# A change to a kernel

A Trainium2 kernel in raw Bass. Each change is traced through the code before it is run; then its result is given, and at the end why.

## The inputs

From the reference program:

~~~python
D_MODEL = 1024
BATCH = 1
SEQ = 1024
DEPTH = 1
HEAD_DIM = 64
NSA_HEADS = 8
NSA_KV_HEADS = 2
NSA_GROUP = NSA_HEADS // NSA_KV_HEADS
CMP_LEN = 32
CMP_STRIDE = 16
CMP_HIDDEN = 256
SEL_BLOCK = 64
SEL_TOPN = 16
NSA_WINDOW = 512
SEL_QBLK = 64
FORCE_SCORE = 1e4
DIL_PAIRS = ((128, 1), (512, 4), (2048, 16))
N_DIL_GROUPS = 3
DIL_HEADS_PER_GROUP = 4
DIL_HEADS = N_DIL_GROUPS * DIL_HEADS_PER_GROUP
QBLK = 128
NUM_BUCKETS = 32
REL_MAX_DIST = 2048
N_BIAS_HEADS = NSA_HEADS + DIL_HEADS
N_EXPERT_GROUPS = 4
EXPERTS_PER_GROUP = 8
N_EXPERTS = N_EXPERT_GROUPS * EXPERTS_PER_GROUP
TOPK_IN_GROUP = 2
D_EXPERT = 512
MOE_ROW_BLOCK = 256
RMS_EPS = 1e-6
NSA_Q_W = NSA_HEADS * HEAD_DIM
NSA_KV_W = 3 * 2 * NSA_KV_HEADS * HEAD_DIM
NSA_GATE_W = 3 * NSA_HEADS
DIL_QKV_W = 3 * DIL_HEADS * HEAD_DIM
MERGE_W = 2 * D_MODEL
IN_W = NSA_Q_W + NSA_KV_W + NSA_GATE_W + DIL_QKV_W + MERGE_W
NSA_OUT_W = NSA_HEADS * HEAD_DIM
DIL_OUT_W = DIL_HEADS_PER_GROUP * HEAD_DIM
def setup_inputs(seed: int = 0) -> dict:
    key = jax.random.key(seed)
    ks = jax.random.split(key, 24)
    def nrm(k, shape, s):
        return jax.random.normal(k, shape, jnp.float32) * s
    return {
        "x": nrm(ks[0], (BATCH, SEQ, D_MODEL), 1.0),
        "c": nrm(ks[1], (BATCH, D_MODEL), 1.0),
        "rel_bias": nrm(ks[2], (NUM_BUCKETS, N_BIAS_HEADS), 0.2),
        "ada_w": nrm(ks[3], (DEPTH, D_MODEL, 6 * D_MODEL), D_MODEL ** -0.5),
        "ada_b": nrm(ks[4], (DEPTH, 6 * D_MODEL), 0.01),
        "norm1": 1.0 + nrm(ks[5], (DEPTH, D_MODEL), 0.02),
        "norm2": 1.0 + nrm(ks[6], (DEPTH, D_MODEL), 0.02),
        "w_in": nrm(ks[7], (DEPTH, D_MODEL, IN_W), D_MODEL ** -0.5),
        "cmp_pos": nrm(ks[8], (DEPTH, 2, CMP_LEN, HEAD_DIM), 0.1),
        "cmp_w1": nrm(ks[9], (DEPTH, 2, CMP_LEN * HEAD_DIM, CMP_HIDDEN), (CMP_LEN * HEAD_DIM) ** -0.5),
        "cmp_w2": nrm(ks[10], (DEPTH, 2, CMP_HIDDEN, HEAD_DIM), CMP_HIDDEN ** -0.5),
        "w_up_nsa": nrm(ks[11], (DEPTH, NSA_OUT_W, D_MODEL), NSA_OUT_W ** -0.5),
        "w_up_dil": nrm(ks[12], (DEPTH, DIL_OUT_W, D_MODEL), DIL_OUT_W ** -0.5),
        "w_o": nrm(ks[13], (DEPTH, D_MODEL, D_MODEL), D_MODEL ** -0.5),
        "router_wg": nrm(ks[14], (DEPTH, D_MODEL, N_EXPERT_GROUPS), D_MODEL ** -0.5),
        "router_bg": nrm(ks[15], (DEPTH, N_EXPERT_GROUPS), 0.01),
        "router_we": nrm(ks[16], (DEPTH, D_MODEL, N_EXPERTS), D_MODEL ** -0.5),
        "router_be": nrm(ks[17], (DEPTH, N_EXPERTS), 0.01),
        "exp_w1": nrm(ks[18], (DEPTH, N_EXPERTS, D_MODEL, D_EXPERT), D_MODEL ** -0.5),
        "exp_w3": nrm(ks[19], (DEPTH, N_EXPERTS, D_MODEL, D_EXPERT), D_MODEL ** -0.5),
        "exp_w2": nrm(ks[20], (DEPTH, N_EXPERTS, D_EXPERT, D_MODEL), D_EXPERT ** -0.5),
        "norm_f": 1.0 + nrm(ks[21], (D_MODEL,), 0.02),
    }
def setup_inputs(seed=0):
    import zlib
    import numpy as np
    out = dict(_drawn_inputs(seed))
    spreads = {}
    factors = {'norm1': 2.962,
     'router_bg': 60.8,
     'router_be': 13.49,
     'norm_f': 7.519,
     'norm2': 2.945,
     'cmp_pos': 3.398}
    for name, (base, spread) in spreads.items():
        noise = np.random.default_rng([zlib.crc32(name.encode()), seed]).standard_normal(out[name].shape)
        drawn = base * np.exp(spread * noise) if base else spread * noise
        out[name] = __import__('jax').numpy.asarray(drawn.astype(out[name].dtype))
    for name, factor in factors.items():
        out[name] = (out[name] * factor).astype(out[name].dtype)
    return out
~~~

## The kernel

This version passes the check below. Parts that the changes do not touch are left out, as marked.

~~~python
from contextlib import ExitStack
import numpy as np
import concourse.bass as bass
from concourse import mybir
ALU = mybir.AluOpType
ACT = mybir.ActivationFunctionType
F32 = mybir.dt.float32
I32 = mybir.dt.int32
U32 = mybir.dt.uint32
AX = mybir.AxisListType.X
P = 128
BANK = 512
D = 1024
KD = D // P
S = 1024
NT = S // P
DH = 64
NSA_H, NSA_KV = 8, 2
DIL_G, DIL_H = 3, 4
HEADS = NSA_H + DIL_G * DIL_H
BUCKETS = 32
# ... lines 22 to 29 left out
KE = DE // P
# ... lines 31 to 52 left out
BIASW = _at
K_ID, K_TRI, K_ONE, K_E32, K_M128, K_G4, K_BLK, K_TOK = 0, 128, 256, 384, 416, 424, 428, 476
# ... lines 55 to 60 left out
def shape_constants():
# ... lines 62 to 85 left out
    rows = np.concatenate([
# ... lines 87 to 94 left out
    onehot = (np.arange(BUCKETS + 1)[:, None] == rows[None, :]).astype(np.float32)
# ... lines 96 to 98 left out
        self.sem, self.n = sem, 0
# ... lines 100 to 105 left out
class Core:
    def __init__(self, nc, ctx, args):
        self.nc, self.ctx, self.stage, self.stage_sems = nc, ctx, ctx, []
# ... lines 109 to 112 left out
        self.psum = ctx.enter_context(nc.psum_tensor("psum", [P, 8, BANK], F32))
        self.const = self.sbuf(ctx, "const", [P, K_W])
        self.ident = self.const[:, K_ID:K_ID + P]
        self.vecT = self.sbuf(ctx, "vecT", [P, 104])
        self.cond = self.sbuf(ctx, "cond", [P, KD])
        self.mod = self.sbuf(ctx, "mod", [P, MODS])
        self.modA = self.sbuf(ctx, "modA", [P, 2, KD])
        dram = lambda name, shape, dt=F32: nc.dram_tensor(name, shape, dt).ap()
        self.d_bias = dram("d_bias", (HEADS, BIASW))
# ... lines 122 to 127 left out
        self.d_xn = dram("d_xn", (S, D))
        self.d_sum = dram("d_sum", (S, D))
    def sbuf(self, ctx, name, shape, dt=F32):
        return ctx.enter_context(self.nc.sbuf_tensor("sb_" + name, shape, dt))
    def sem(self, name):
        sem = self.stage.enter_context(self.nc.semaphore(name))
        self.stage_sems.append(sem.num)
        return sem
    def block(self, mem):
        mem.callback(self.clear_semaphores, tuple(self.stage_sems))
        self.stage_sems.clear()
        return mem.enter_context(self.nc.Block())
    def clear_semaphores(self, numbers):
        with self.nc.Block() as block:
            @block.gpsimd
            def _(pool):
                first = min(numbers)
                while first <= max(numbers):
                    last = first
                    while last + 1 in numbers:
                        last += 1
                    pool.sem_clear(range(first, last + 1))
# ... lines 150 to 249 stand in the diff
                dve.tensor_scalar(var[:, two], ss[:, two], 1.0 / D, EPS, ALU.mult, ALU.add).then_inc(s_var, 1)
                dve.wait_ge(s_std, i + 1)
                dve.reciprocal(rstd[:, two], std[:, two]).then_inc(s_rstd, 1)
# ... lines 253 to 275 stand in the diff
        def _(pe):
# ... lines 277 to 291 stand in the diff
                if i >= 2:
# ... lines 293 to 300 stand in the diff
    (C_KV + 2 * P, 2 * P, R_SK, 1, 1.0),
    (C_DIL, P, R_DQ, 3, SCALE),
    (C_DIL + DILW, P, R_DK, 3, 1.0),
)
RV = 2 * P + 3 * NSA_H
def dilated_tokens(group, slot):
    if group == 0:
        return lambda h: h[:, slot * P:(slot + 1) * P]
    if group == 1:
        r, b = divmod(slot, 2)
        return lambda h: h[:, 512 * b + r:512 * b + r + 509:4]
    return lambda h: h[:, slot:slot + 8 * (P - 1) + 1:8]
def spread_bias(eng, k, s_tab):
    rows = lambda seg, head, start, dims: bass.AP(k.d_bias.tensor, head * BIASW + SEG[seg][0] + start, dims)
    n = 0
    for dst, seg, head, heads, w in ((k.d_sel, "sel", 0, NSA_H, S), (k.d_win, "win", 0, NSA_H, WIN_TILES * P),
                                     (k.d_dtab[0], "d0", 8, DIL_H, 2 * P), (k.d_dtab[1], "d1", 12, DIL_H, 2 * P),
                                     (k.d_dtab[2][:, :, 0:P], "d2", 16, DIL_H, P)):
        eng.dma_start(dst, rows(seg, head, P - 1, [[BIASW, heads], [-1, P], [1, w]])).then_inc(s_tab, 16)
        n += 16
    for h in range(NSA_H):
        eng.dma_start(k.d_cmp[h].rearrange("(a b) v -> b a v", a=8)[:, :, 0:119],
                      rows("cmp", h, 7, [[126, 16], [-1, 8], [1, 119]])).then_inc(s_tab, 16)
        n += 16
    return n
def stage_projections(k, hT, vS, vD, gates, w1c, w2c, kc, vc, spare, ahead):
    nc = k.nc
# ... lines 328 to 334 stand in the diff
        graw = ahead.graw
# ... lines 336 to 342 stand in the diff
        s_h0, s_h1, s_eva, s_evd, s_v, s_va, s_vd = (k.sem("b_" + n) for n in (
            "half0_ps", "half1_ps", "half0_out", "half1_out", "v_ps", "v_act", "v_dve"))
        s_kT = k.s_kT
        s_zero, s_blk, s_hid, s_gelu, s_o, s_out, s_table = (k.sem("b_cmp_" + n) for n in (
            "zero", "blocks", "hidden", "gelu", "out_ps", "out", "tables"))
        w_in = k.w_in[0].rearrange("(k p) n -> p k n", p=P)
        pairs_before = [sum(r[3] for r in RUNS[:i]) for i in range(len(RUNS))]
        npairs = sum(r[3] for r in RUNS)
        vjobs = [(s, t) for s in range(4) for t in range(NT)]
        OUT_AT = 6
        block = k.block(mem)
# ... lines 354 to 360 stand in the diff
                        sp.dma_start(wq[s], w_in[:, :, bass.ds(i * (2 * P) + (col + gap * s), P)]
                                     ).then_inc(s_w[s], 16)
            for s in range(2):
                sp.wait_ge(s_store[s], 16 * (npairs + 1))
            sp.wait_ge(s_hid, 4)
            for br, row in ((0, R_SK), (1, R_WK)):
                for x in range(2):
                    sp.dma_start(ahead.keys[DH * x:DH * (x + 1), br, :, :],
                                 k.d_qk[row:row + P, :].rearrange("(h d) t -> d h t", d=DH)).then_inc(ahead.s_keys, 16)
            for i in range(NSA_H // 2):
                sp.dma_start(spare[:, i, :], k.d_qk[R_Q + P * i:R_Q + P * (i + 1), :]).then_inc(ahead.s_q[i], 16)
# ... lines 372 to 374 left out
            ahead.load_bias(sp, k, 0)
            sp.wait_ge(s_out, 3)
        @block.gpsimd
        def _(pool):
            tables = spread_bias(pool, k, s_tab)
            pool.memset(vS[:, :, :, DH:DH + 1], 1.0).then_inc(s_ones, 1)
            pool.memset(vD[:, :, :, :, DH:DH + 1], 1.0).then_inc(s_ones, 1)
# ... lines 382 to 385 left out
            for kv in range(2):
                pool.wait_ge(s_store[kv], 16 * (pairs_before[1] + 2))
                src = k.d_qk[R_CK + P * kv:R_CK + P * (kv + 1), :].rearrange("(h d) t -> d h t", d=DH)
                pool.dma_start(kT2[0:DH, kv], src).then_inc(s_kT, 16)
                pool.dma_start(kT2[DH:P, kv, :, 0:S - 1], src[:, :, 1:S]).then_inc(s_kT, 16)
            pool.wait_ge(s_kT, 64)
            for kv in range(2):
                for lp in range(LP):
# ... lines 394 to 396 left out
                    pool.tensor_scalar(dst, src, k.vecT[:, col:col + 1], None, ALU.add).then_inc(s_blk, 1)
# ... lines 398 to 401 left out
        def _(act):
            act.sem_inc(s_eva, 2)
            for s in range(2):
                act.sem_inc(s_store[s], 16)
            for run, (col, gap, row, n, scale) in enumerate(RUNS):
                if run == 1:
                    act.dma_start(wva[:, :, 0:P], w_in[:, :, C_SELV:C_SELV + P]).then_inc(s_wv[0], 16)
                    act.dma_start(wva[:, :, P:RV], w_in[:, :, C_WINV:C_GATE + 3 * NSA_H]).then_inc(s_wv[0], 16)
                    for g in range(DIL_G):
                        c0 = C_DIL + 2 * DILW + 256 * g
                        act.dma_start(wvd[:, g], w_in[:, :, c0:c0 + 256]).then_inc(s_wv[g + 1], 16)
# ... lines 413 to 416 left out
                with act.Fori(0, n) as i:
                    g = i + pairs_before[run]
                    for s in range(2):
                        act.wait_ge(s_h0, 2 * g + (s + 1))
                        act.wait_ge(s_store[s], 16 * g + 16)
                        act.activation(stage[s][:, 0, :], k.psum[:, 2 * s, :], ACT.Copy, scale=scale
                                       ).then_inc(s_eva, 1)
                        act.wait_ge(s_eva, 2 * g + (s + 3))
                        act.wait_ge(s_evd, 2 * g + (s + 3))
# ... lines 426 to 443 left out
        def _(dve):
            dve.sem_inc(s_evd, 2)
            for run, (col, gap, row, n, scale) in enumerate(RUNS):
                with dve.Fori(0, n) as i:
                    g = i + pairs_before[run]
                    for s in range(2):
                        dve.wait_ge(s_h1, 2 * g + (s + 3))
                        dve.wait_ge(s_store[s], 16 * g + 16)
                        dve.tensor_scalar(stage[s][:, 1, :], k.psum[:, 2 * s + 1, :], scale, None, ALU.mult
                                          ).then_inc(s_evd, 1)
            for n, (s, t) in enumerate(vjobs):
                if n == OUT_AT:
                    dve.wait_ge(s_zero, 3)
                    dve.wait_ge(s_o, 1)
                    for x in range(2):
                        dve.tensor_copy(kc[DH * x:DH * (x + 1), x, :], k.psum[0:DH, 0, 0:NSA_KV * NC]).then_inc(s_out, 1)
                    dve.wait_ge(s_o, 2)
                    dve.tensor_copy(vc[0:NC, :, 0:DH], k.psum[0:NC, 2, 0:NSA_KV * DH].rearrange("p (h d) -> p h d", d=DH)
                                    ).then_inc(s_out, 1)
# ... lines 463 to 470 left out
        def _(pe):
            pe.sem_inc(s_h1, 2)
            for run, (col, gap, row, n, scale) in enumerate(RUNS):
                with pe.Fori(0, n) as i:
                    g = i + pairs_before[run]
                    for s in range(2):
                        pe.wait_ge(s_w[s], 16 * g + 16)
                        for half in range(2):
                            pe.wait_ge(s_evd if half else s_eva, 2 * g + (s + 1))
# ... lines 480 to 484 left out
            for n, (s, t) in enumerate(vjobs):
# ... lines 486 to 490 left out
                for kk in range(KD):
                    rhs = wva[:, kk, :] if s == 0 else wvd[:, s - 1, kk, :]
                    mm = pe.matmul(k.psum[:, 4 + n % 4, 0:rhs.shape[-1]], tokens(hT[:, kk, :]), rhs,
                                   start=(kk == 0), stop=(kk == KD - 1))
                mm.then_inc(s_v, 1)
                if n == 1:
                    pe.wait_ge(s_cw, 64)
                    pe.wait_ge(s_eva, 2 * npairs + 2)
                    pe.wait_ge(s_evd, 2 * npairs + 2)
# ... lines 500 to 518 left out
                    mm.then_inc(s_o, 1)
class Ahead:
    def __init__(self, k, ctx, hold):
        self.keys_all = hold.all[:, 0:2 * NSA_KV * S]
        self.keys = self.keys_all.rearrange("p (b h t) -> p b h t", b=2, h=NSA_KV)
        self.b_sel = [[k.sbuf(ctx, f"n_b_sel{i}{x}", [P, S]) for x in range(2)] for i in range(2)]
        self.b_win_all = k.sbuf(ctx, "n_b_win", [P, 4 * WIN_TILES * P])
        self.b_win = [[self.b_win_all[:, (2 * i + x) * WIN_TILES * P:(2 * i + x + 1) * WIN_TILES * P] for x in range(2)]
                      for i in range(2)]
# ... lines 528 to 533 stand in the diff
    def load_bias(self, eng, k, i):
        for x in range(2):
            h = 2 * i + x
            eng.dma_start(self.b_sel[i % 2][x][:, :], k.d_sel[h]).then_inc(self.s_b[i % 2], 16)
            eng.dma_start(self.b_win[i % 2][x], k.d_win[h]).then_inc(self.s_b[i % 2], 16)
            eng.dma_start(self.b_cmp[i % 2][x][:, 0:119], k.d_cmp[h][:, 0:119]).then_inc(self.s_b[i % 2], 16)
TURNED = 8
class Turns:
    def __init__(self, steps, banks):
        self.banks = banks
        self.chunks, self.engine, self.count = [], [], []
        done = {0: 0, 1: 0}
        for jobs in steps:
            tiles = [(x, n, j) for x in range(2) for n, width in enumerate(jobs) for j in range(width)]
            mine = []
            for first in range(0, len(tiles), 4):
# ... lines 550 to 552 left out
                done[e] += 1
                self.count.append(done[e])
# ... lines 555 to 557 left out
    def step_of(self, c):
        return next(s for s, mine in enumerate(self.chunks) if mine[-1][0] >= c)
    def of(self, s, engine):
        return [(c, part) for c, part in self.chunks[s] if self.engine[c] == engine]
def stage_nsa(k, vS, gates, kc, vc, o_nsa, q, ahead, turned):
    assert S // 64 <= 16
    nc = k.nc
    with ExitStack() as mem:
        k.stage = mem
        sb = lambda n, s, d=F32: k.sbuf(mem, "d_" + n, s, d)
        PAIRS = NSA_H // 2
        keys, b_sel, b_win, b_cmp = ahead.keys, ahead.b_sel, ahead.b_win, ahead.b_cmp
# ... lines 570 to 578 left out
        s_passed, s_clear = (k.sem("d_" + n) for n in ("passed", "cleared"))
        (s_scores, s_biased, s_probs, s_turned, s_cact, s_cdve, s_summed, s_small, s_scaled, s_added, s_fin) = (
            k.sem("d_" + n) for n in ("scores", "biased", "probs", "turned", "copied_act", "copied_dve", "summed",
# ... lines 582 to 590 left out
        NS = len(steps)
        OUT = 7
        before = [sum(2 * len(kinds) for _, _, kinds in steps[:s]) for s in range(NS + 1)]
# ... lines 594 to 612 left out
        def _(pe):
            pe.wait_ge(s_keys, 64)
            for s in range(NS + 2):
                if s < NS:
# ... lines 617 to 622 left out
                    for n, kind in enumerate(kinds):
                        lo, off = low(t, kind), offset(t, kind)
                        for col in range(0, width(t, kind), BANK):
                            for x in range(2):
# ... lines 627 to 630 left out
                                at = (off + col) % BANK
# ... lines 632 to 664 left out
        def _(act):
            def copy(c, part):
                n = len(part) * P
                act.wait_ge(s_turned, c + 1)
                if c >= TURNED:
                    act.wait_ge(s_summed, turns.step_of(c - TURNED) + 1)
                act.copy(turned[c % TURNED][:, 0:n], k.psum[:, 4 + c % 3, 0:n]).then_inc(s_cact, 1)
# ... lines 672 to 687 left out
        def _(dve):
            dve.wait_ge(s_clear, 4)
            for s in range(NS + 3):
                v = s - 3
                if 0 <= v and v % 2 == 1:
# ... lines 693 to 695 left out
                    sums = k.psum[:, OUT, 0:6 * (DH + 1)].rearrange("p (a d) -> p a d", d=DH + 1)
# ... lines 697 to 742 left out
def stage_dilated(k, vD, spare, turned, hold):
    nc = k.nc
    with ExitStack() as mem:
        k.stage = mem
        sb = lambda n, s, d=F32: k.sbuf(mem, "e_" + n, s, d)
# ... lines 748 to 761 left out
        NS = len(steps)
        def ntiles(s, m):
            n, slot = steps[s]
# ... lines 765 to 768 left out
        def score_keys(s, m, half):
            n, slot = steps[s]
            g, slot = sets[n][1], slot + m
# ... lines 772 to 785 left out
        def _(sp):
# ... lines 787 to 799 left out
            for n, (i, g) in enumerate(sets):
# ... lines 801 to 805 left out
                rows = k.d_dil[g, :, 2 * i:2 * i + 2, :]
# ... lines 807 to 819 left out
        def _(pe):
            for s in range(NS + 2):
                if s < NS:
                    n, slot = steps[s]
# ... lines 824 to 846 left out
                if 0 <= v < NS:
                    n, slot = steps[v]
# ... lines 849 to 862 left out
        def _(act):
            def copy(c, part):
                w = len(part) * P
                act.wait_ge(s_turned, c + 1)
                if c >= TURNED:
                    act.wait_ge(s_summed, turns.step_of(c - TURNED) + 1)
                act.copy(turned[c % TURNED][:, 0:w], k.psum[:, 4 + c % 2, 0:w]).then_inc(s_cact, 1)
            for s in range(NS + 1):
                mine = turns.of(s - 1, 0) if s >= 1 else []
                if s < NS:
                    n, slot = steps[s]
# ... lines 874 to 884 left out
        def _(dve):
            for s in range(NS + 3):
                v = s - 3
                if 0 <= v:
                    n, slot = steps[v]
# ... lines 890 to 893 left out
                if s < NS:
                    n, slot = steps[s]
# ... lines 896 to 914 left out
class Hold:
    def __init__(self, k, ctx):
        self.all = k.sbuf(ctx, "hold", [P, 2 * 2 * KD * P + 2 * 6 * P])
# ... lines 918 to 924 left out
        self.s_w = [k.sem(f"g_w{i}") for i in range(2)]
        self.s_u = [k.sem(f"g_u{i}") for i in range(2)]
    def load_gates(self, eng, k, c):
        w_in = k.w_in[0].rearrange("(k p) n -> p k n", p=P)
# ... lines 929 to 931 left out
    def load_ups(self, eng, k, c):
        cols = slice(c * P, (c + 1) * P)
# ... lines 934 to 936 left out
def stage_merge(k, hT, oT, o_nsa, sg, mT, g1row, g2row, w_o, hold, s_wo):
    nc = k.nc
    with ExitStack() as mem:
        k.stage = mem
        sb = lambda n, s, d=F32: k.sbuf(mem, "g_" + n, s, d)
        HB = BANK // 2
        ada = sb("ada", [P, KD, HB])
        acc = [sb(f"acc{i}", [P, HB]) for i in range(4)]
        dl = w_o[:, :, :].rearrange("p a b -> p (a b)")[:, 0:DIL_G * NT * DIL_H * (DH + 2)].rearrange(
            "p (g t h c) -> p g t h c", g=DIL_G, t=NT, h=DIL_H)
        part = [mT[:, 2 * g:2 * g + 2, :].rearrange("p a b -> p (a b)").rearrange("p (t h d) -> p t h d", t=NT, h=DIL_H)
# ... lines 948 to 952 left out
        s_dl, s_v, s_ew, s_sum, s_tr, s_eva, s_evd = (k.sem("g_" + n) for n in (
            "dil", "dve", "dil_weights", "dil_sum", "transposed", "evac_act", "evac_dve"))
        s_ada, s_gb, s_acc, s_modps, s_mod, s_modA = (k.sem("g_" + n) for n in (
            "ada", "ada_b", "acc", "mod_ps", "mod", "modA"))
        s_gate, s_sig, s_up, s_mul, s_merged = (k.sem("g_" + n) for n in ("gates", "sigmoids", "ups", "products", "merged"))
        ada_w = k.ada_w[0].rearrange("(k p) n -> p k n", p=P)
# ... lines 959 to 961 left out
        by_dve = (9, 11)
# ... lines 963 to 988 left out
        def _(dve):
# ... lines 990 to 1028 left out
            def modulation(u):
                g, part_ = divmod(u, 4)
                dve.wait_ge(s_modps, u + 1)
                if g in (0, 3):
                    if u == 0:
                        dve.wait_ge(s_gb, 32)
                    dst = (g2row if g else g1row)[:, part_ * HB:(part_ + 1) * HB]
                    dve.tensor_tensor(dst, k.psum[:, 6 + u % 2, 0:HB], dst, ALU.add).then_inc(s_mod, 1)
                else:
                    at = 16 + 2 * u
                    dve.tensor_tensor(k.mod[:, at:at + 2], k.psum[:, 6 + u % 2, 0:2], k.vecT[:, 24 + at:26 + at], ALU.add
                                      ).then_inc(s_mod, 1)
# ... lines 1041 to 1065 left out
        def _(act):
            def copies(ns):
                for n in ns:
                    c, tg = groups[n]
                    act.wait_ge(s_tr, n + 1)
                    act.copy(oT[:, c, tg * BANK:(tg + 1) * BANK], k.psum[:, 4 + n % 4, :]).then_inc(s_eva, 1)
# ... lines 1072 to 1084 left out
            def turn(ns):
                for n in ns:
                    c, tg = groups[n]
                    if n >= 4:
                        pe.wait_ge(s_eva, act_count[n - 4])
                    if n == 8:
                        pe.wait_ge(s_sum, 1)
                    for q in range(4):
                        t = 4 * tg + q
                        src = o_nsa[:, t, c * P:(c + 1) * P] if c < 4 else \
                            o_dil[:, t].rearrange("p h d -> p (h d)")[:, (c - 4) * P:(c - 3) * P]
                        mm = pe.transpose(k.psum[:, 4 + n % 4, q * P:(q + 1) * P], src, k.ident)
                    mm.then_inc(s_tr, 1)
# ... lines 1098 to 1144 left out
        sb = lambda n, s, d=F32: k.sbuf(mem, "h_" + n, s, d)
# ... lines 1146 to 1148 left out
        sq = sb("sq", [P, D])
        ss, var, std, rstd = (sb(n, [P, NT]) for n in ("ss", "var", "std", "rstd"))
        wr = sb("wr", [P, KD, NG + NE])
        rb = sb("rb", [P, NG + NE])
        (s_in, s_o, s_mul, s_x, s_ss, s_var, s_std, s_rstd, s_xn, s_tr, s_ha, s_hd, s_log, s_logc) = (
            k.sem("h_" + n) for n in ("in", "out_ps", "gated", "x2", "ss", "var", "std", "rstd", "xn",
                                      "transposed", "h_act", "h_dve", "logits_ps", "logits"))
# ... lines 1156 to 1178 left out
            def turn(t):
                pe.wait_ge(s_xn, t + 1)
                if t >= 1:
                    pe.wait_ge(s_ha, 4 * t)
                    pe.wait_ge(s_hd, 4 * t)
                for kk in range(KD):
                    tr = pe.transpose(k.psum[:, 4 + kk // 4, (kk % 4) * P:(kk % 4 + 1) * P],
                                      xn[t % 2][:, kk * P:(kk + 1) * P], k.ident)
                    if kk % 4 == 3:
                        tr.then_inc(s_tr, 1)
# ... lines 1189 to 1271 left out
NBIG, CAPB, CAPS = 12, P, P // 2
# ... lines 1273 to 1275 left out
RING = 10
# ... lines 1277 to 1281 left out
def stage_moe(k, rows, logits, g2row):
    nc = k.nc
    with ExitStack() as mem:
        k.stage = mem
        sb = lambda n, s, d=F32: k.sbuf(mem, "m_" + n, s, d)
# ... lines 1287 to 1291 left out
        hT = sb("hT", [P, KE, P])
# ... lines 1293 to 1302 left out
        ss, var, std, rstd = (sb(n, [P, NT]) for n in ("ss", "var", "std", "rstd"))
        gate_w = lambda slot: ring[slot].rearrange("p (k n) -> p k n", k=KD)
        down_w = lambda slot: ring[slot].rearrange("p (c n) -> p c n", c=KE)
        at = [0]
        def scratch(*shape):
# ... lines 1308 to 1310 left out
            slot, first = RING - 4 + at[0] // (4 * D), at[0] % (4 * D)
            if first + n > 4 * D:
                slot, first = slot + 1, 0
            at[0] = (slot - RING + 4) * 4 * D + first + n
            flat = ring[slot][:, first:first + n]
# ... lines 1316 to 1325 left out
        both = scratch(NT + 1, NE)
# ... lines 1327 to 1341 left out
        s_w = [k.sem(f"m_w{i}") for i in range(RING)]
# ... lines 1343 to 1351 left out
        s_ss, s_var, s_std, s_rstd, s_fin = (k.sem("m_" + n) for n in (
# ... lines 1353 to 1368 left out
        def _(sp):
            sp.wait_ge(s_be, 1)
            for b in range(NE):
                e = sp.value_load(be_i[0:1, order[b]:order[b] + 1], min_val=0, max_val=NE - 1)
                for i, w in enumerate((k.exp_w1, k.exp_w3, k.exp_w2)):
# ... lines 1374 to 1376 left out
                    if n >= RING:
                        last, part = divmod(n - RING, 3)
# ... lines 1379 to 1404 left out
        def _(pool):
            halves = k.d_xn.rearrange("s (h d) -> (s h) d", h=2)
            sums = k.d_sum.rearrange("s (h d) -> (s h) d", h=2)
# ... lines 1408 to 1513 left out
        def _(dve):
            const = lambda c, n: k.const[:, c:c + n]
# ... lines 1516 to 1626 left out
            for half in range(2):
                part = slice(CAPS * half, CAPS * (half + 1))
# ... lines 1629 to 1675 left out
        def _(pe):
# ... lines 1677 to 1690 left out
            def turn(src, w, done):
                for kk in range(KD if w == CAPB else KD // 2):
                    tr = pe.transpose(k.psum[:, 2 + kk // 4, (kk % 4) * P:(kk % 4 + 1) * P],
                                      src[:, kk * P:(kk + 1) * P], k.ident)
                tr.then_inc(done, 1)
            def gate_up(c, w, x, views):
                for which in range(2):
                    col = (2 * (c % 2) + which) * w
                    for kk in range(KD):
# ... lines 1700 to 1702 left out
                        else:
                            for h in range(2):
                                part = slice(w * h, w * (h + 1))
# ... lines 1706 to 1718 left out
            for b in range(NE):
                views = [gate_w(slot_of(b, 0)), gate_w(slot_of(b, 1))]
                pe.wait_ge(s_xT, b + 1)
                pe.wait_ge(s_w[slot_of(b, 0)], loads(b, 0))
                pe.wait_ge(s_w[slot_of(b, 1)], loads(b, 1))
# ... lines 1724 to 1730 left out
                if b + 1 < NE:
                    pe.wait_ge(s_g[(b + 1) % 2], gathers(b + 1))
                    turn(xg[(b + 1) % 2], width[b + 1], s_turned)
                if b >= 2:
                    pe.wait_ge(s_ys, b - 1)
                pe.wait_ge(s_w[slot_of(b, 2)], loads(b, 2))
# ... lines 1737 to 1745 left out
            with pe.If(n > 0):
                with pe.Fori(0, NOVER) as i:
                    with pe.If(i < n):
                        pe.wait_ge(s_og, 16 * i + 16)
                        turn(xg[0], CAPB, s_ot)
                        pe.wait_ge(s_oxT, i + 1)
                        pe.wait_ge(s_ow, 48 * i + 48)
                        for c in range(KE):
                            mm = gate_up(c, CAPB, xT[0], [gate_w(0), gate_w(1)])
                        mm.then_inc(s_ogu, 1)
                        pe.wait_ge(s_ohid, 2 * i + 2)
                        pe.wait_ge(s_oys, i + 1)
                        for c in range(KE):
                            mm = down(c, CAPB, 4, down_w(2))
                        mm.then_inc(s_oy, 1)
def build(nc, args):
# ... lines 1762 to 1778 stand in the diff
            turned = [room[:, (NT + i) * BANK:(NT + i + 1) * BANK] for i in range(TURNED)]
            sg = [room[:, (NT + 2 * i) * BANK:(NT + 2 * i + 2) * BANK].rearrange("p (g t) -> p g t", g=2) for i in range(4)]
            with ExitStack() as kv:
                vD = k.sbuf(kv, "vD", [P, DIL_G, NT, DIL_H, DH + 1])
                with ExitStack() as nsa:
                    vS = k.sbuf(nsa, "vS", [P, NT, 4, DH + 1])
                    gates = k.sbuf(nsa, "gates", [P, NT, 3 * NSA_H])
                    kc = k.sbuf(nsa, "kc", [P, 2, NSA_KV * NC])
# ... lines 1787 to 1792 stand in the diff
            mT = k.sbuf(mix, "mT", [P, KD, S])
            g1row = k.sbuf(mix, "g1row", [P, D])
            w_o = k.sbuf(mix, "w_o_sb", [P, KD, D])
            stage_merge(k, rows, oT, o_nsa, sg, mT, g1row, g2row, w_o, hold, s_wo)
            stage_out(k, mT, g1row, w_o, rows, logits, s_wo, room)
        stage_moe(k, rows, logits, g2row)
def kernel(**inputs):
    import numpy as _np
    import concourse.bacc as _bacc
# ... lines 1802 to 1811 left out
    args["out"] = nc.dram_tensor("out_0_dram", (1, S, D), _mybir.dt.float32, kind="ExternalOutput").ap()
# ... lines 1813 to 1815 left out
~~~

## The check

Each version is built for the chip and then run in the instruction-level simulator with its race detector on. The run must end, and the outputs must be finite and agree with the reference within bounds. A version can fail by a data race, a semaphore race, a deadlock, NaN or inf, wrong values, a read of memory that it has not written, or a refusal by the build. The simulator fills memory that was never written with NaN and refuses most reads of bytes that still belong to an earlier tile.

## Change 1, to the kernel above

~~~diff
--- before.py
+++ after.py
@@ -150,100 +150,117 @@
                     first = min([n for n in numbers if n > last], default=last + 1)
 def settle(eng, passed):
     eng.sem_inc(passed, 1)
-def load_mod_weights(eng, k, ada, slot, group, loaded):
-    eng.dma_start(ada[:, slot], k.ada_w[0].rearrange("(k p) n -> p k n", p=P)[:, :, group * BANK:(group + 1) * BANK]
-                  ).then_inc(loaded, 16)
-def mod_products(eng, k, ada, slot, acc, count, before, passed=None):
-    for kk in range(KD):
-        if kk:
-            eng.wait_ge(count, before + kk)
-        if passed is not None:
-            settle(eng, passed)
-        c = k.cond[:, kk:kk + 1]
-        (eng.scalar_tensor_tensor(acc, ada[:, slot, kk, :], c, acc, ALU.mult, ALU.add) if kk else
-         eng.tensor_scalar(acc, ada[:, slot, 0, :], c, None, ALU.mult)).then_inc(count, 1)
-def mod_columns(pe, k, acc, bank, n, done):
-    for j in range(n):
-        mm = pe.matmul(k.psum[:, bank, j:j + 1], acc[:, j * P:(j + 1) * P], k.const[:, K_ONE:K_ONE + 1],
-                       start=True, stop=True)
-    mm.then_inc(done, 1)
-def stage_condition_and_norm(k, hT):
+ADA_AT = (0, D, BANK, D + BANK)
+def stage_condition_and_norm(k, hT, room, oT, hold, vD, ahead):
     nc = k.nc
     with ExitStack() as mem:
         k.stage = mem
         sb = lambda n, s, d=F32: k.sbuf(mem, "a_" + n, s, d)
+        HB = BANK // 2
         vec = sb("vec", [104, P])
         relb = sb("relb", [BUCKETS + 1, HEADS])
         onehot = sb("onehot", [BUCKETS + 1, BIASW])
-        brow = sb("brow", [HEADS, BIASW])
-        xs = sb("xs", [P, NT, D])
-        sq = sb("sq", [P, 2, D])
+        acc = sb("acc", [P, 4, HB])
         ss, var, std, rstd = (sb(n, [P, NT]) for n in ("ss", "var", "std", "rstd"))
-        ada = sb("ada", [P, 4, KD, BANK])
-        acc = sb("acc", [P, 4 * BANK])
-        s_vec, s_const, s_oh, s_brow_out = (k.sem("a_" + n) for n in ("vec", "const", "onehot", "brow_out"))
-        s_x = [k.sem(f"a_x{i}") for i in range(4)]
+        xs = room[:, 0:NT * D].rearrange("p (t d) -> p t d", t=NT)
+        sq = [ahead.b_win_all[:, D * i:D * (i + 1)] for i in range(2)]
+        brow = [ahead.b_sel[1][i // 2][0:HEADS, BANK * (i % 2):BANK * (i % 2 + 1)] for i in range(4)]
+        flat = (oT[:, :, :].rearrange("p a b -> p (a b)"), hold.all[:, :],
+                vD[:, :, :, :, :].rearrange("p g t h d -> p (g t h d)"))
+        ada = [f[:, 0:KD * BANK].rearrange("p (k n) -> p k n", k=KD) for f in flat]
+        s_vec, s_const, s_oh = (k.sem("a_" + n) for n in ("vec", "const", "onehot"))
+        s_x = [k.sem(f"a_x{t}") for t in range(NT)]
         s_ada = [k.sem(f"a_ada{i}") for i in range(4)]
         (s_mask, s_vecps, s_vecT, s_cond, s_bps, s_brow, s_ss, s_var, s_std, s_rstd, s_xn, s_tr, s_evd, s_eva,
-         s_acc, s_mod, s_modA, s_out) = (k.sem("a_" + n) for n in (
+         s_acc, s_direct, s_mod, s_sums, s_modA, s_out) = (k.sem("a_" + n) for n in (
              "mask", "vecps", "vecT", "cond", "bias_ps", "brow", "ss", "var", "std", "rstd", "xn", "transposed",
-             "evac_dve", "evac_act", "acc", "mod", "modA", "modulated"))
+             "evac_dve", "evac_act", "acc", "direct", "mod", "sums", "modA", "modulated"))
         nbias = -(-BIASW // BANK)
         bias_cols = [slice(i * BANK, min(BIASW, (i + 1) * BANK)) for i in range(nbias)]
+        by_dve = lambda c: c % 4 == 0
+        evacs = [(sum(by_dve(n) for n in range(c + 1)), sum(not by_dve(n) for n in range(c + 1))) for c in range(2 * NT)]
         block = k.block(mem)
+        def evacuate(copy, c):
+            t, half = divmod(c, 2)
+            return copy(hT[:, 4 * half:4 * half + 4, t * P:(t + 1) * P],
+                        k.psum[:, 4 + c % 4, :].rearrange("p (k c) -> p k c", k=4))
         @block.sync
         def _(sp):
-            vw = lambda ap: ap.rearrange("a (k p) -> (a k) p", p=P)
-            sp.dma_start(vec[0:8, :], vw(k.c)).then_inc(s_vec, 16)
-            sp.dma_start(vec[8:16, :], vw(k.norm1)).then_inc(s_vec, 16)
-            sp.dma_start(vec[16:24, :], vw(k.norm2)).then_inc(s_vec, 16)
-            sp.dma_start(vec[24:72, :], vw(k.ada_b)).then_inc(s_vec, 16)
-            sp.dma_start(vec[72:104, :], k.cmp_pos[0].rearrange("a (l two) d -> (a l) (two d)", two=2)
-                         ).then_inc(s_vec, 16)
             xv = k.x[0].rearrange("(t p) d -> p t d", p=P)
-            for i in range(4):
-                sp.dma_start(xs[:, 2 * i:2 * i + 2, :], xv[:, 2 * i:2 * i + 2, :]).then_inc(s_x[i], 16)
-            for g in range(4):
-                load_mod_weights(sp, k, ada, g, g, s_ada[g])
-            sp.wait_ge(s_brow, nbias)
-            sp.dma_start(k.d_bias, brow[:, :]).then_inc(s_brow_out, 16)
-            sp.wait_ge(s_brow_out, 16)
+            ada_w = k.ada_w[0].rearrange("(k p) n -> p k n", p=P)
+            for t in range(NT):
+                sp.dma_start(xs[:, t, :], xv[:, t, :]).then_inc(s_x[t], 16)
+            for i in range(3):
+                sp.dma_start(ada[i], ada_w[:, :, ADA_AT[i]:ADA_AT[i] + BANK]).then_inc(s_ada[i], 16)
+            sp.wait_ge(s_acc, KD)
+            sp.wait_ge(s_direct, 1)
+            sp.dma_start(ada[0], ada_w[:, :, ADA_AT[3]:ADA_AT[3] + BANK]).then_inc(s_ada[3], 16)
+            w_in = k.w_in[0].rearrange("(k p) n -> p k n", p=P)
+            for s in range(2):
+                sp.dma_start(ahead.wq[s], w_in[:, :, P * s:P * (s + 1)]).then_inc(ahead.s_wq[s], 16)
         @block.gpsimd
         def _(pool):
             pool.memset(relb[BUCKETS:BUCKETS + 1, :], MASKED).then_inc(s_mask, 1)
+            for i, cols in enumerate(bias_cols):
+                pool.wait_ge(s_brow, i + 1)
+                pool.dma_start(k.d_bias[:, cols], brow[i % 4][:, 0:cols.stop - cols.start]).then_inc(k.s_brow_out[i % 4], 16)
+            for i in range(4):
+                pool.wait_ge(k.s_brow_out[i], 16 * len(bias_cols[i::4]))
         @block.scalar
         def _(act):
+            vw = lambda ap: ap.rearrange("a (k p) -> (a k) p", p=P)
+            act.dma_start(vec[0:8, :], vw(k.c)).then_inc(s_vec, 16)
+            act.dma_start(vec[8:16, :], vw(k.norm1)).then_inc(s_vec, 16)
+            act.dma_start(vec[16:24, :], vw(k.norm2)).then_inc(s_vec, 16)
+            act.dma_start(vec[24:72, :], vw(k.ada_b)).then_inc(s_vec, 16)
+            act.dma_start(vec[72:104, :], k.cmp_pos[0].rearrange("a (l two) d -> (a l) (two d)", two=2)
+                          ).then_inc(s_vec, 16)
             act.dma_start(k.const[:, :], k.c_small).then_inc(s_const, 16)
             act.dma_start(relb[0:BUCKETS, :], k.rel_bias).then_inc(s_oh, 16)
             act.dma_start(onehot[:, :], k.c_onehot).then_inc(s_oh, 16)
             act.wait_ge(s_vecT, 1)
             act.activation(k.cond[:, :], k.vecT[:, 0:8], ACT.Silu).then_inc(s_cond, 1)
-            for i in range(4):
-                act.wait_ge(s_x[i], 16)
-                for t in (2 * i, 2 * i + 1):
-                    if t >= 2:
-                        act.wait_ge(s_ss, t - 1)
-                    act.activation(sq[:, t % 2, :], xs[:, t, :], ACT.Square, accum_out=ss[:, t:t + 1]
-                                   ).then_inc(s_ss, 1)
+            def square(t):
+                act.wait_ge(s_x[t], 16)
+                if t >= 2:
+                    act.wait_ge(s_ss, t - 1)
+                act.activation(sq[t % 2], xs[:, t, :], ACT.Square, accum_out=ss[:, t:t + 1]).then_inc(s_ss, 1)
+            def root(i):
                 act.wait_ge(s_var, i + 1)
                 act.activation(std[:, 2 * i:2 * i + 2], var[:, 2 * i:2 * i + 2], ACT.Sqrt).then_inc(s_std, 1)
-                for t in (2 * i, 2 * i + 1):
-                    act.wait_ge(s_tr, 2 * t + 2)
-                    act.copy(hT[:, 4:8, t * P:(t + 1) * P],
-                             k.psum[:, 4 + (2 * t + 1) % 4, :].rearrange("p (k c) -> p k c", k=4)).then_inc(s_eva, 1)
-            for i, cols in enumerate(bias_cols):
-                act.wait_ge(s_bps, i + 1)
-                act.copy(brow[:, cols], k.psum[0:HEADS, 2 + i % 2, 0:cols.stop - cols.start]).then_inc(s_brow, 1)
-            act.wait_ge(s_modA, 2)
-            act.wait_ge(s_eva, NT)
-            act.wait_ge(s_evd, NT)
-            for kk in range(5, KD):
+            def copies(t):
+                for c in (2 * t, 2 * t + 1):
+                    if not by_dve(c):
+                        act.wait_ge(s_tr, c + 1)
+                        evacuate(act.copy, c).then_inc(s_eva, 1)
+            for t in range(3):
+                square(t)
+            for i in range(4):
+                root(i)
+                for t in (2 * i + 3, 2 * i + 4):
+                    if t < NT:
+                        square(t)
+                if i >= 1:
+                    copies(2 * i - 2)
+                    copies(2 * i - 1)
+            copies(NT - 2)
+            copies(NT - 1)
+            act.wait_ge(s_eva, evacs[-1][1])
+            act.wait_ge(s_evd, evacs[-1][0])
+            for kk in (0, 1, 2, 3, 7):
+                act.wait_ge(s_modA, 1 if kk < 4 else 2)
                 act.activation(hT[:, kk, :], hT[:, kk, :], ACT.Identity, scale=k.modA[:, 0, kk:kk + 1],
                                bias=k.mod[:, kk:kk + 1]).then_inc(s_out, 1)
         @block.vector
         def _(dve):
             dve.wait_ge(s_vecps, 1)
             dve.tensor_copy(k.vecT[:, :], k.psum[:, 0, 0:104]).then_inc(s_vecT, 1)
+            for i, cols in enumerate(bias_cols):
+                n = cols.stop - cols.start
+                dve.wait_ge(s_bps, i + 1)
+                if i >= 4:
+                    dve.wait_ge(k.s_brow_out[i % 4], 16 * (i // 4))
+                dve.tensor_copy(brow[i % 4][:, 0:n], k.psum[0:HEADS, 2 + i % 2, 0:n]).then_inc(s_brow, 1)
             for i in range(4):
                 two = slice(2 * i, 2 * i + 2)
                 dve.wait_ge(s_ss, 2 * i + 2)
@@ -253,23 +270,38 @@
                 dve.wait_ge(s_rstd, i + 1)
                 for t in (2 * i, 2 * i + 1):
                     dve.tensor_scalar(xs[:, t, :], xs[:, t, :], rstd[:, t:t + 1], None, ALU.mult).then_inc(s_xn, 1)
-                for t in (2 * i, 2 * i + 1):
-                    dve.wait_ge(s_tr, 2 * t + 1)
-                    dve.tensor_copy(hT[:, 0:4, t * P:(t + 1) * P],
-                                    k.psum[:, 4 + (2 * t) % 4, :].rearrange("p (k c) -> p k c", k=4)).then_inc(s_evd, 1)
+                for c in range(4 * i, 4 * i + 4):
+                    if by_dve(c):
+                        dve.wait_ge(s_tr, c + 1)
+                        evacuate(dve.tensor_copy, c).then_inc(s_evd, 1)
+            def sums(i):
+                dve.wait_ge(s_ada[i], 16)
+                for kk in range(KD):
+                    if kk:
+                        dve.wait_ge(s_acc, KD * i + kk)
+                    c, w = k.cond[:, kk:kk + 1], ada[i % 3][:, kk, 0:HB]
+                    (dve.scalar_tensor_tensor(acc[:, i, :], w, c, acc[:, i, :], ALU.mult, ALU.add) if kk else
+                     dve.tensor_scalar(acc[:, i, :], w, c, None, ALU.mult)).then_inc(s_acc, 1)
+            def modulation(part):
+                sh, sc = slice(4 * part, 4 * part + 4), slice(8 + 4 * part, 12 + 4 * part)
+                dve.wait_ge(s_mod, part + 1)
+                dve.tensor_tensor(k.mod[:, sh], k.psum[:, 1 - part, sh], k.vecT[:, 24 + 4 * part:28 + 4 * part], ALU.add
+                                  ).then_inc(s_sums, 1)
+                dve.tensor_tensor(k.mod[:, sc], k.psum[:, 1 - part, sc], k.vecT[:, 32 + 4 * part:36 + 4 * part], ALU.add
+                                  ).then_inc(s_sums, 1)
+                dve.wait_ge(s_sums, 2 * part + 2)
+                dve.scalar_tensor_tensor(k.modA[:, 0, sh], k.mod[:, sc], 1.0, k.vecT[:, 8 + 4 * part:12 + 4 * part],
+                                         ALU.add, ALU.mult).then_inc(s_modA, 1)
             dve.wait_ge(s_cond, 1)
-            for g in range(4):
-                dve.wait_ge(s_ada[g], 16)
-                mod_products(dve, k, ada, g, acc[:, g * BANK:(g + 1) * BANK], s_acc, KD * g)
-            dve.wait_ge(s_mod, 1)
-            dve.tensor_tensor(k.mod[:, 0:16], k.psum[:, 1, 0:16], k.vecT[:, 24:40], ALU.add).then_inc(s_modA, 1)
-            dve.wait_ge(s_modA, 1)
-            dve.scalar_tensor_tensor(k.modA[:, 0, :], k.mod[:, 8:16], 1.0, k.vecT[:, 8:16], ALU.add, ALU.mult
-                                     ).then_inc(s_modA, 1)
+            for i in range(3):
+                sums(i)
+            modulation(0)
+            sums(3)
+            modulation(1)
             dve.wait_ge(s_modA, 2)
-            dve.wait_ge(s_evd, NT)
-            dve.wait_ge(s_eva, NT)
-            for kk in range(5):
+            dve.wait_ge(s_evd, evacs[-1][0])
+            dve.wait_ge(s_eva, evacs[-1][1])
+            for kk in (4, 5, 6):
                 dve.tensor_scalar(hT[:, kk, :], hT[:, kk, :], k.modA[:, 0, kk:kk + 1], k.mod[:, kk:kk + 1],
                                   ALU.mult, ALU.add).then_inc(s_out, 1)
         @block.tensor
@@ -277,15 +309,6 @@
             pe.wait_ge(s_vec, 80)
             pe.wait_ge(s_const, 16)
             pe.transpose(k.psum[:, 0, 0:104], vec[:, :], k.ident[0:104, 0:104]).then_inc(s_vecps, 1)
-            for c in range(2 * NT):
-                t, half = divmod(c, 2)
-                pe.wait_ge(s_xn, t + 1)
-                if c >= 4:
-                    pe.wait_ge(s_eva if half else s_evd, (c - 4) // 2 + 1)
-                for j in range(4):
-                    d0 = (4 * half + j) * P
-                    tr = pe.transpose(k.psum[:, 4 + c % 4, j * P:(j + 1) * P], xs[:, t, d0:d0 + P], k.ident)
-                tr.then_inc(s_tr, 1)
             pe.wait_ge(s_oh, 32)
             pe.wait_ge(s_mask, 1)
             for i, cols in enumerate(bias_cols):
@@ -293,8 +316,43 @@
                     pe.wait_ge(s_brow, i - 1)
                 pe.matmul(k.psum[0:HEADS, 2 + i % 2, 0:cols.stop - cols.start], relb[:, :], onehot[:, cols],
                           start=True, stop=True).then_inc(s_bps, 1)
-            pe.wait_ge(s_acc, 4 * KD)
-            mod_columns(pe, k, acc, 1, 16, s_mod)
+            def turn(t):
+                pe.wait_ge(s_xn, t + 1)
+                for c in (2 * t, 2 * t + 1):
+                    if c >= 4:
+                        pe.wait_ge(s_evd if by_dve(c - 4) else s_eva, evacs[c - 4][0 if by_dve(c - 4) else 1])
+                    for j in range(4):
+                        d0 = (4 * (c % 2) + j) * P
+                        tr = pe.transpose(k.psum[:, 4 + c % 4, j * P:(j + 1) * P], xs[:, t, d0:d0 + P], k.ident)
+                    tr.then_inc(s_tr, 1)
+            def direct(i):
+                pe.wait_ge(s_ada[i], 16)
+                for j in (2, 3):
+                    at = ADA_AT[i] // P + j
+                    for kk in range(KD):
+                        mm = pe.matmul(k.psum[:, 1 - i // 2, at:at + 1], ada[i % 3][:, kk, j * P:(j + 1) * P], k.cond[:, kk:kk + 1],
+                                       start=(kk == 0), stop=(kk == KD - 1))
+                mm.then_inc(s_direct, 1)
+            def summed(i):
+                pe.wait_ge(s_acc, KD * (i + 1))
+                for j in range(2):
+                    at = ADA_AT[i] // P + j
+                    mm = pe.matmul(k.psum[:, 1 - i // 2, at:at + 1], acc[:, i, j * P:(j + 1) * P], k.const[:, K_ONE:K_ONE + 1],
+                                   start=True, stop=True)
+                return mm
+            pe.wait_ge(s_cond, 1)
+            for t in range(6):
+                turn(t)
+            direct(0)
+            for t in range(6, NT):
+                turn(t)
+            direct(1)
+            summed(0)
+            direct(2)
+            summed(1).then_inc(s_mod, 1)
+            direct(3)
+            summed(2)
+            summed(3).then_inc(s_mod, 1)
 RUNS = (
     (C_Q, P, R_Q, 2, SCALE),
     (C_KV, P, R_CK, 1, 1.0),
@@ -328,7 +386,7 @@
     with ExitStack() as mem:
         k.stage = mem
         sb = lambda n, s, d=F32: k.sbuf(mem, "b_" + n, s, d)
-        wq = [ahead.b_sel[0][x][:, :].rearrange("p (k c) -> p k c", k=KD) for x in range(2)]
+        wq, s_w = ahead.wq, ahead.s_wq
         stage = [ahead.b_sel[1][x][:, :].rearrange("p (a b) -> p a b", a=2) for x in range(2)]
         wva = ahead.b_win_all[:, 0:KD * RV].rearrange("p (k c) -> p k c", k=KD)
         wvd = sb("wvd", [P, DIL_G, KD, 256])
@@ -336,7 +394,6 @@
         kT2 = spare[:, 0:4, :].rearrange("p (a h) t -> p a h t", a=2)
         blk = ahead.keys_all[:, 0:2 * LP * NSA_KV * NC].rearrange("p (a l c) -> p a l c", a=2, l=LP)
         act1 = ahead.gelu
-        s_w = [k.sem(f"b_w{i}") for i in range(2)]
         s_store = [k.sem(f"b_store{i}") for i in range(2)]
         s_tab, s_ones, s_cw = k.sem("b_tables"), k.sem("b_ones"), k.sem("b_cmp_weights")
         s_wv = [k.sem(f"b_wv{i}") for i in range(4)]
@@ -354,7 +411,7 @@
         @block.sync
         def _(sp):
             for run, (col, gap, row, n, scale) in enumerate(RUNS):
-                with sp.Fori(0, n) as i:
+                with sp.Fori(0 if run else 1, n) as i:
                     g = i + pairs_before[run]
                     for s in range(2):
                         sp.wait_ge(s_h1, 2 * g + (s + 1))
@@ -528,6 +585,8 @@
         self.b_cmp = [[hold.rest[:, 120 * (2 * i + x):120 * (2 * i + x + 1)] for x in range(2)] for i in range(2)]
         self.gelu = hold.rest[:, 480:480 + 4 * NSA_KV * NC].rearrange("p (a c n) -> p a c n", a=2, c=2)
         self.graw = hold.rest[:, 1024:1024 + NT * 3 * NSA_H].rearrange("p (t h) -> p t h", t=NT)
+        self.wq = [self.b_sel[0][x][:, :].rearrange("p (k c) -> p k c", k=KD) for x in range(2)]
+        self.s_wq = [k.sem(f"b_w{i}") for i in range(2)]
         self.s_keys = k.sem("n_keys")
         self.s_q = [k.sem(f"n_q{i}") for i in range(NSA_H // 2)]
         self.s_b = [k.sem(f"n_bias{i}") for i in range(2)]
@@ -1762,17 +1821,15 @@
     with ExitStack() as ctx:
         k = Core(nc, ctx, args)
         s_wo = k.sem("w_o")
-        k.s_kT = k.sem("cmp_rows")
+        k.s_kT, k.s_brow_out = k.sem("cmp_rows"), [k.sem(f"bias_rows{i}") for i in range(4)]
         k.stage_sems.clear()
         rows = k.sbuf(ctx, "rows", [P, KD, S])
         logits = k.sbuf(ctx, "logits", [P, NT, NG + NE])
         g2row = k.sbuf(ctx, "g2row", [P, D])
-        stage_condition_and_norm(k, rows)
         with ExitStack() as mix:
             oT = k.sbuf(mix, "oT", [P, 6, S])
             hold = Hold(k, mix)
             room = k.sbuf(mix, "room", [P, 2 * LP * CMP_HID + 4 * DH])
-            k.stage_sems.clear()
             w1c = room[:, 0:2 * LP * CMP_HID].rearrange("p (a l n) -> p a l n", a=2, l=LP)
             w2c = room[:, 2 * LP * CMP_HID:].rearrange("p (a c d) -> p a c d", a=2, c=2)
             o_nsa = room[:, 0:NT * NSA_H * DH].rearrange("p (t c) -> p t c", t=NT)
@@ -1787,6 +1844,7 @@
                     vc = k.sbuf(nsa, "vc", [P, NSA_KV, DH + 1])
                     ahead = Ahead(k, nsa, hold)
                     k.stage_sems.clear()
+                    stage_condition_and_norm(k, rows, room, oT, hold, vD, ahead)
                     stage_projections(k, rows, vS, vD, gates, w1c, w2c, kc, vc, oT, ahead)
                     stage_nsa(k, vS, gates, kc, vc, o_nsa, oT, ahead, turned)
                 stage_dilated(k, vD, oT, turned, hold)
~~~

### Trace

1. Hunks in order.
- Hunk 1: `load_mod_weights`, `mod_products`, `mod_columns` go. `ADA_AT` is added. `xs` moves into `room`, `sq` into `b_win_all`, `brow` into `b_sel[1]`, `ada[0..2]` into `oT`, `hold.all`, `vD`. New: `s_direct`, `s_sums`, eight `s_x`, `k.s_brow_out[0..3]`. SP loads x, ada, `wq`; Pool stores bias rows; ACT is reordered.
- Hunk 2: DVE evacuates chunks `c % 4 == 0`; `sums`, `modulation`; banks 0, 1.
- Hunks 3, 4: PE bias matmuls come first; `turn`, `direct`, `summed`; banks 0, 1, 4..7.
- Hunks 5 to 8: `wq`, `s_w` move to `Ahead`; SP's run 0 loop starts at 1.
- Hunks 9, 10: the stage is called inside `nsa`; one `stage_sems.clear()` goes.

2. Removed helpers: are they still called in `stage_merge`? Those lines are left out. The printed code there has its own `ada` of width `HB`. `settle` stays.

3. Alias sizes. `ada[i]` needs 8·512 = 4096 floats. `oT` has 6144; `hold.all` 4096 + 1536 = 5632; `vD` 3·8·4·65 = 6240. `sq` needs 2048 of 4·WIN_TILES·128; `wva` already takes 8·280 = 2240 there. `xs` needs 8192; `turned` reaches (8+7+1)·512 = 8192 of `room`. `brow` is 20 partitions by 512 of a 1024-wide row. All five hosts are distinct tensors. BIASW is left out, so the space total with `onehot` now live beside `mix`, `kv`, `nsa` cannot be formed.

4. Bias ring. PE i writes bank 2 + i%2 after `if i >= 2: pe.wait_ge(s_brow, i - 1)`: copy i−2 done. DVE i waits `s_bps ≥ i+1`, and for i = 4 waits `s_brow_out[0] ≥ 16`, for i = 9 `s_brow_out[1] ≥ 32`: the earlier store of that slot. Can two DMAs be in flight on one slot semaphore? Store i+4 needs copy i+4, which waits for store i in full. The final wait `16 * len(bias_cols[i::4])` counts every store, so `d_bias` has landed before the block ends. `relb`, `onehot` are covered by `s_oh ≥ 32`, `s_mask ≥ 1`.

5. Squares. ACT order: sq0, sq1, sq2, root0, sq3, sq4, root1, sq5, sq6, copies 0, 1, root2, sq7, copies 2, 3, root3, copies 4 to 7. `square(2)` waits `s_ss ≥ 1` before reusing `sq[0]`; `square(7)` waits 6, square 5 done. root i needs `s_var ≥ i+1`, hence `s_ss ≥ 2i+2`: root1 needs 4 (five issued), root2 6 (seven), root3 8 (eight). DVE scales `xs[t]` in place only after `s_ss ≥ 2i+2`.

6. Transposes and cycles. `evacs[c]` = (c//4+1, c − c//4); last (4, 12). Chunk 4 waits `s_evd ≥ 1` (chunk 0, bank 4). Chunk 5 waits `s_eva ≥ evacs[1][1]` = 1; chunk 15 waits `evacs[11][1]` = 9, the ninth ACT chunk among 1,2,3,5,6,7,9,10,11, bank 7. Does a cycle form? DVE trip 1 needs chunk 4, gated by its own chunk 0. Chunk 5 needs ACT copies(0), which follows root1 only. DVE trip 2 needs chunk 8, after chunks 5 to 7, needing ACT chunks 1 to 3: issued before root2. Chunks 9 to 11 need ACT chunks 5 to 7, after root2, whose `var` DVE trip 2 makes first. Then `direct(0)` needs only `s_ada[0]` and `s_cond`. Chunk 12 needs `s_xn ≥ 7`, root3, which follows copies 2, 3. Chunks 13 to 15 need copies 4, 5, after root3. Every wait is reachable.

7. Reload of `ada[0]`. Readers are `sums(0)` and `direct(0)`; SP waits `s_acc ≥ KD` and `s_direct ≥ 1` first. `sums(3)` and `direct(3)` wait `s_ada[3]` and read `ada[3 % 3]`. PE blocks at `direct(3)` after `summed(1)`, which needs `s_acc ≥ 16`; nothing in DVE's first three sums waits on PE.

8. Columns. ADA_AT//P = 0, 8, 4, 12; bank 1 − i//2 gives bank 1 for i = 0, 1 (columns 0..3, 8..11) and bank 0 for i = 2, 3 (4..7, 12..15). `modulation(0)` reads bank 1 at 0:4, 8:12; `modulation(1)` bank 0 at 4:8, 12:16. Bias columns `24 + 4·part` and `32 + 4·part` match ada_b rows, `8 + 4·part` norm1. `summed` covers j = 0, 1 from `acc` (columns 0:256), `direct` j = 2, 3.

9. Written-bits. The Trainium skill, PSUM — Partial Sum Buffer, says a first matmul clears the bank's bits but not its data. Each `direct` group runs its eight matmuls consecutively, so no group is open when another starts; finished columns keep their data.

10. Bank conflicts. DVE reads bank 1 after `s_mod ≥ 1`. That increment sits on the last matmul of `summed(1)`; the Trainium skill, TensorE: Matmul & The Clock Gate, states that matmuls finish in program order, so directs 0, 1 and `summed(0)` are done. PE writes only bank 0 afterwards. Does `direct(2)` overrun the `vecT` copy out of bank 0? `pe.wait_ge(s_cond, 1)` precedes it, and Silu waited `s_vecT`. `modulation(1)` waits `s_mod ≥ 2`, the last PE instruction.

11. DVE same-engine reads. `sums(1)`, kk = 1 waits 9: eight earlier plus its own first write. `sums(3)` kk = 7 waits 31; `summed(3)` waits 32. `s_sums ≥ 2·part + 2` precedes the read of `mod[:, sc]`. `vecT` reads follow `s_cond`.

12. Final scaling. ACT rows 0 to 3 wait `s_modA ≥ 1`, row 7 waits 2; DVE rows 4 to 6 wait 2. Both wait `s_eva ≥ 12`, `s_evd ≥ 4`. The rows are disjoint and cover 0..7.

13. `wq` prefetch. Old pair 0 loaded column `col + gap·s` = C_Q + 128·s; the new load uses 128·s; the reference places Q first, C_Q itself is left out. Each `s_wq[s]` gets 16, so PE's `16·g + 16` at g = 0 is met; SP at g = 1, s = 0 waits `s_h1 ≥ 3`, PE's seed of 2 plus pair 0's slot 0. `s_wq` is made in `Ahead`, followed by `k.stage_sems.clear()`, so the stage's clear skips it; that same clear also covers `Hold`'s semaphores. `k.stage` is still `ctx` there. The DMA stays in flight past the block end with no wait in this stage; `b_sel[0]` is touched by nothing until PE's wait. The Trainium skill does not say how a block's end treats such a DMA. `s_kT` and `ahead.load_bias` span blocks too, with waits in the consumer.

14. Weighing. No wait is unreachable, no count disagrees, and each aliased buffer is finished before the block ends: every x and ada load is waited on. The riskiest new access is the reload into `ada[0]`, closed by `sp.wait_ge(s_acc, KD)` and `sp.wait_ge(s_direct, 1)`; next the cross-block `wq` load, closed by `pe.wait_ge(s_w[s], 16 * g + 16)`. SBUF space stays unsummed. The version is expected to pass.

Verdict before the run: it passes the check (chance of passing: 72 in 100).

### Result

The version passed the check. It also gave the right result on a Trainium2 chip.

## Why change 1 passed

A near version failed with a data race:

~~~text
PsumBankConflict: PSUM bank conflict (core 0): DVE READ(psum) and the earlier PE WRITE(psum) both use PSUM bank 1, partitions 0-31, and nothing orders them: the earlier instruction is PE instruction #136 and engine DVE is only synchronized with PE instructions through #127.
Prior Instruction I-496 :  PE Matmult out=[dt.float32@psum_set+527:[[4096, 128], [1, 1]]] in=[dt.float32@sb_cond_set:[[8, 128], [1, 1]], dt.float32@sb_oT_set+384:[[6144, 128], [1, 128]]] start_tensor_calc=True stop_tensor_calc=False tile_size=(128, 128) tile_position=(0, 0) 
[cut]
~~~

From that version to this one:

~~~diff
--- before.py
+++ after.py
@@ -286,7 +286,7 @@
                 sh, sc = slice(4 * part, 4 * part + 4), slice(8 + 4 * part, 12 + 4 * part)
                 dve.wait_ge(s_mod, part + 1)
-                dve.tensor_tensor(k.mod[:, sh], k.psum[:, 1, sh], k.vecT[:, 24 + 4 * part:28 + 4 * part], ALU.add
+                dve.tensor_tensor(k.mod[:, sh], k.psum[:, 1 - part, sh], k.vecT[:, 24 + 4 * part:28 + 4 * part], ALU.add
                                   ).then_inc(s_sums, 1)
-                dve.tensor_tensor(k.mod[:, sc], k.psum[:, 1, sc], k.vecT[:, 32 + 4 * part:36 + 4 * part], ALU.add
+                dve.tensor_tensor(k.mod[:, sc], k.psum[:, 1 - part, sc], k.vecT[:, 32 + 4 * part:36 + 4 * part], ALU.add
                                   ).then_inc(s_sums, 1)
                 dve.wait_ge(s_sums, 2 * part + 2)
@@ -331,5 +331,5 @@
                     at = ADA_AT[i] // P + j
                     for kk in range(KD):
-                        mm = pe.matmul(k.psum[:, 1, at:at + 1], ada[i % 3][:, kk, j * P:(j + 1) * P], k.cond[:, kk:kk + 1],
+                        mm = pe.matmul(k.psum[:, 1 - i // 2, at:at + 1], ada[i % 3][:, kk, j * P:(j + 1) * P], k.cond[:, kk:kk + 1],
                                        start=(kk == 0), stop=(kk == KD - 1))
                 mm.then_inc(s_direct, 1)
@@ -338,5 +338,5 @@
                 for j in range(2):
                     at = ADA_AT[i] // P + j
-                    mm = pe.matmul(k.psum[:, 1, at:at + 1], acc[:, i, j * P:(j + 1) * P], k.const[:, K_ONE:K_ONE + 1],
+                    mm = pe.matmul(k.psum[:, 1 - i // 2, at:at + 1], acc[:, i, j * P:(j + 1) * P], k.const[:, K_ONE:K_ONE + 1],
                                    start=True, stop=True)
                 return mm
~~~

The change splits the modulation into two halves, so VectorE reads finished sums out of PSUM while TensorE still produces the rest. `modulation(0)` waits only for `s_mod` at 1, raised by `summed(1).then_inc(s_mod, 1)`; `direct(3)`, `summed(2)` and `summed(3)` come after it. The deciding rule is in the Trainium skill, PSUM — Partial Sum Buffer: two engines on one bank and quadrant collide even at different columns, so PSUM is guarded by bank. The message applies that rule.

The near version kept every column in `k.psum[:, 1, ...]`. Its message names a DVE read of bank 1 and a PE matmul of `sb_cond` with `sb_oT`: `ada[0]`, hence `direct(0)` or `direct(3)`. Offset 527 = 512 + 15 is bank 1, column 15 = `ADA_AT[3] // P + 3`, and offset 384 is j = 3: `direct(3)`. The read is in `modulation(0)`, at columns 0:4 or 8:12, disjoint from 15: `modulation(1)` waits for `s_mod` at 2, after `direct(3)`, and the step from #127 to #136 matches the eight matmuls of j = 2 and the first of j = 3 that follow `summed(1)`.

Here `1 - i // 2` sends i = 2, 3 to bank 0, and `1 - part` reads bank 1 first, which no matmul writes after `summed(1)`. `modulation(1)` reads bank 0 after `s_mod` reaches 2. The earlier `vecT` copy out of bank 0 is covered by `pe.wait_ge(s_cond, 1)`.

The trace in hindsight. Step 10 decided it, on step 8's bank map: after `summed(1)` PE writes only bank 0, and `pe.wait_ge(s_cond, 1)` covers the `vecT` copy. Two details are false, neither deciding. Step 3 counts five hosts where the diff names six: `room`, `b_win_all`, `b_sel[1]` (itself two tensors), `oT`, `hold.all` and `vD`. Step 13 cites `s_kT` as spanning blocks, but its four DMAs are issued and awaited by `pool.wait_ge(s_kT, 64)` inside one block. Step 14 ranked the `ada[0]` reload as riskiest and left out the bank split, where the near version failed. Steps 2, 3 and 13 rested on left-out lines: callers of the removed helpers, WIN_TILES and BIASW, C_Q. The pass settles those: the build found space, the values agree, and the `wq` load left in flight across the block end drew no report.

To carry over. When a change lets one engine read part of a PSUM result while TensorE still writes the rest, list every matmul issued after the increment the reader waits on and check that none targets the reader's bank and quadrant unless TensorE first waits for that read; different columns give no protection.
